# A change to a kernel

A Trainium2 kernel in raw Bass. Each change is traced through the code before it is run; then its result is given, and at the end why.

## The inputs

From the reference program:

~~~python
D_MODEL = 1024
BATCH = 1
SEQ = 4096
DEPTH = 1
CHUNK = 64
HEAD_DIM = 64
A_Q_HEADS = 8
A_KV_HEADS = 2
A_GROUP = A_Q_HEADS // A_KV_HEADS
A_WINDOW = 128
A_BACK_CHUNKS = A_WINDOW // CHUNK - 1
A_WIDTH = A_Q_HEADS * HEAD_DIM
A_KV_WIDTH = A_KV_HEADS * HEAD_DIM
B_HEADS = 8
B_BACK_CHUNKS = 8
B_MAX_REL = 128
B_WIDTH = B_HEADS * HEAD_DIM
N_BRANCHES = 2
ROT_DIM = HEAD_DIM // 4
ROPE_THETA = 500000.0
EPS = 1e-5
NEG_INF = -1e30
IN_SPLITS = [A_WIDTH, A_KV_WIDTH, A_KV_WIDTH, A_WIDTH,
             B_WIDTH, B_WIDTH, B_WIDTH, B_WIDTH,
             D_MODEL, D_MODEL]
IN_TOTAL = int(sum(IN_SPLITS))
kernel_name = "hybrid_swa_sink_chunked_relpos_block"
_drawn_inputs = setup_inputs
def setup_inputs(seed: int = 0) -> dict:
    key = jax.random.key(seed)
    ks = jax.random.split(key, 12)
    f32 = jnp.float32
    x = jax.random.normal(ks[0], (BATCH, SEQ, D_MODEL), f32)
    norm_g = 1.0 + 0.02 * jax.random.normal(ks[1], (DEPTH, D_MODEL), f32)
    w_in = jax.random.normal(ks[2], (DEPTH, D_MODEL, IN_TOTAL), f32) * D_MODEL ** -0.5
    a_sinks = 0.5 * jax.random.normal(ks[3], (DEPTH, A_Q_HEADS), f32)
    b_rel_bias = 0.1 * jax.random.normal(ks[4], (DEPTH, B_HEADS, 2 * B_MAX_REL + 1), f32)
    w_br_a = jax.random.normal(ks[5], (DEPTH, A_WIDTH, D_MODEL), f32) * A_WIDTH ** -0.5
    w_br_b = jax.random.normal(ks[6], (DEPTH, B_WIDTH, D_MODEL), f32) * B_WIDTH ** -0.5
    gate_bias = 0.02 * jax.random.normal(ks[7], (DEPTH, N_BRANCHES, D_MODEL), f32)
    w_out = jax.random.normal(ks[8], (DEPTH, D_MODEL, D_MODEL), f32) * D_MODEL ** -0.5
    final_g = 1.0 + 0.02 * jax.random.normal(ks[9], (D_MODEL,), f32)
    return {"x": x, "norm_g": norm_g, "w_in": w_in, "a_sinks": a_sinks,
            "b_rel_bias": b_rel_bias, "w_br_a": w_br_a, "w_br_b": w_br_b,
            "gate_bias": gate_bias, "w_out": w_out, "final_g": final_g}
def setup_inputs(seed=0):
    import zlib
    import numpy as np
    out = dict(_drawn_inputs(seed))
    spreads = {}
    factors = {'norm_g': 8.0, 'a_sinks': 8.0, 'b_rel_bias': 8.0, 'gate_bias': 8.0, 'final_g': 2.85}
    for name, (base, spread) in spreads.items():
        noise = np.random.default_rng([zlib.crc32(name.encode()), seed]).standard_normal(out[name].shape)
        drawn = base * np.exp(spread * noise) if base else spread * noise
        out[name] = __import__('jax').numpy.asarray(drawn.astype(out[name].dtype))
    for name, factor in factors.items():
        out[name] = (out[name] * factor).astype(out[name].dtype)
    return out
~~~

## The kernel

This version passes the check below. Parts that the changes do not touch are left out, as marked.

~~~python
import concourse.bass as bass
from concourse import mybir
import numpy as np
FP32 = mybir.dt.float32
FP32R = mybir.dt.float32r
BF16 = mybir.dt.bfloat16
ALU = mybir.AluOpType
ACT = mybir.ActivationFunctionType
AX = mybir.AxisListType
P = 128
D = 1024
KT = D // P
SEQ = 4096
BLK = 512
TT = BLK // P
NBLK = SEQ // BLK
HD = 64
PAIRS = 4
SETS = 2 * PAIRS
CHUNK = 64
A_KEYS = 2 * P
B_KEYS = 5 * P
B_HALF = B_KEYS // 2
BACK = B_KEYS // P - 1
NEG = -1e30
EPS = 1e-5
SCALE = HD ** -0.5
ORDER = [0, 4, 1, 5, 2, 6, 3, 7]
POS = {s: n for n, s in enumerate(ORDER)}
A_TURNS = [[(0, 0), (1, 0)], [(0, 1), (1, 1)], [(0, 2), (1, 2)], [(0, 3), (1, 3), (0, -1), (1, -1)]]
B_TURNS = [[(0, -1)], [(1, -1)], [(0, 0)], [(1, 0)], [(0, -2)], [(1, -2)], [(0, 1)], [(1, 1)],
           [(0, -3), (1, -3)], [(0, 2), (1, 2)], [(0, -4), (1, -4), (0, 3), (1, 3)]]
A_BURSTS = [[0], [1], [2], [3, -1]]
B_BURSTS = [[-1], [0], [-2], [1], [-3], [2], [-4, 3]]
A_OUT = (0, 1, 1, 0)
B_OUT = (0, 1, 0, 1, 0, 0, 1, 0, 0, 1, 0)
RING = 4
def turns_of(s):
    return A_TURNS if s < PAIRS else B_TURNS
def bursts_of(s):
    return A_BURSTS if s < PAIRS else B_BURSTS
# ... lines 42 to 65 left out
AHEAD = 3
HALVES = 2
O_TILES = KT // HALVES
V_BANK = 1
SQUARED_AT = (4, 5, 8, 10)
SPREAD_AT = 12
BROADCAST_AT = 17
NORMED_AT = 18
TILES = weight_tiles()
NW = len(TILES)
assert NW % 2 == 0 and len(set(TILES)) == NW
O_BANKED = 2
A_BEATS = "T0 F G T1 V0 F H D T2 V1 S0 F E0 T3 V2 F S1 V3 F E1 F F S2 F E2 F F S3 F E3 F"
B_BEATS = "F T0 F G T1 F H D T2 V0 F T3 F T4 V1 S0 F T5 E0 F T6 V2 S1 F T7 E1 F T8 V3 S2 F T9 E2 V4 S3 T10 F E3 V5 F V6"
BEATS_QUARTERS = 12
NORM_AFTER = 4
EARLY = 1
ROW_PARTS = 4
SPLIT_AT = (3, 1)
KEPT = range(PAIRS - 1, SETS)
QUARTERS = 4
def block_plan():
    plan = []
    def tile(name, n):
        i = TILES.index((name, n))
        return [[("mm", i, c)] for c in range(QUARTERS - 1)] + [[("mm", i, QUARTERS - 1), ("job", name, n)]]
    def tiles(first, last):
        return [g for t in TILES[TILES.index(first):TILES.index(last) + 1] for g in tile(*t)]
    q, v, k4 = tile("q", 0), tile("v", 0), tile("k", 4)
# ... lines 95 to 171 left out
        half, kk = divmod(e, O_TILES)
# ... lines 173 to 199 left out
PLAN = block_plan()
def check_plan():
    assert [step[1] for step in PLAN if step[:1] == ("mm",) and step[2] == 0] == list(range(NW))
USES_ACC = ("job", "turn_v", "rope_k", "rope", "norm")
check_plan()
def numbered(steps, kinds):
    return {step: n for n, step in enumerate(s for s in steps if s[0] in kinds)}
BRANCH = (("job", "ya"), ("job", "yb"))
JOB = numbered([s for s in PLAN if s[:2] not in BRANCH], USES_ACC)
NJOB = len(JOB)
def accumulators():
    where, used, tiles, open_ = {}, [0, 0], 0, False
    for step in PLAN:
        if step[0] == "mm" and TILES[step[1]][0] not in ("br", "o", "vt"):
            if step[2]:
                continue
            job_, bank_, open_ = ("job", *TILES[step[1]]), tiles % 2, True
            tiles += 1
        elif step[0] == "job" and step in JOB:
            open_ = False
            continue
        elif step[0] == "claim_o":
            job_, bank_ = step, step[1]
        elif step[0] == "claim_v":
            job_, bank_ = step, V_BANK
        elif step in JOB:
            job_, bank_ = step, (tiles - 1 - open_) % 2
        else:
            continue
        where[job_] = (bank_, used[bank_])
        used[bank_] += 1
    assert tiles % 2 == 0
    return where, used
WHERE, ON_BANK = accumulators()
ROPE_NO = numbered(PLAN, ("rope_k", "rope"))
NROPE = PAIRS + 1
KEEP_NO = numbered(PLAN, ("keep_k", "keep_v"))
NKEEP = len(KEEP_NO)
NUNIT = 2 * SETS * TT
NTILE = SETS * TT
def turn_table(first):
    no, on = {}, [0, 0]
    for step in PLAN:
        if step[0] == "turn_p" and segments(step[1], step[2], first):
            engine = (A_OUT if step[1] < PAIRS else B_OUT)[step[2]]
            on[engine] += 1
            no[step[1:]] = (len(no), engine, on[engine])
    assert len(no) % RING == 0
    return no, on
FIRST_TURN, FIRST_ON = turn_table(True)
TURN, TURN_ON = turn_table(False)
# ... lines 251 to 254 left out
def check_ring():
    for first, table in ((True, FIRST_TURN), (False, TURN)):
        done, at_ = {}, {}
        for i, step in enumerate(PLAN):
            if step[0] == "values":
                for turn in turns_for(step[1], step[2], first):
                    done[turn] = i
            elif step[0] == "turn_p":
                at_[step[1:]] = i
        order = list(table)
        for k, turn in enumerate(order):
            assert k < RING or done[order[k - RING]] < at_[turn], (first, turn)
check_ring()
def program(nc, x, x_t, w, near, far, sinks, norm_g, final_g, gate_b, rope_tab, perm, eye, out):
    off = [(nc.sbuf_base + 63) // 64 * 64]
    def at(name, shape, dt, offset):
        return nc.alloc_sbuf_tensor_at(name, shape, dt, offset=offset)
    def sb(name, shape, dt=FP32):
        size = int(np.prod(shape[1:])) * (2 if dt == BF16 else 4)
        here = off[0]
        off[0] += (size + 63) // 64 * 64
        return at(name, shape, dt, here)
    h_hi = sb("h_hi", [P, KT, BLK], FP32R)
    h_lo = sb("h_lo", [P, KT, BLK], FP32R)
    w_raw = [sb(f"w_raw{i}", [P, KT * P]) for i in range(2)]
    w_hi = [sb(f"w_hi{i}", [P, KT * P], FP32R) for i in range(2)]
    w_lo = [sb(f"w_lo{i}", [P, KT * P], FP32R) for i in range(2)]
    k_b = sb("k_b", [P, PAIRS, 2 * BLK])
    v_b = sb("v_b", [P, 2 * TT, PAIRS * P])
    k_a = sb("k_a", [P, P + BLK])
    v_a = sb("v_a", [P, 1 + TT, P])
    q_at = off[0]
    q = [sb(f"q{i}", [P, BLK]) for i in range(2)]
# ... lines 288 to 341 left out
    acc = [nc.alloc_psum_tensor(f"acc{i}", [P, BLK], FP32) for i in range(2)]
    sc = [nc.alloc_psum_tensor(f"sc{i}", [P, 2, BLK], FP32) for i in range(2)]
    ps_pt = nc.alloc_psum_tensor("ps_pt", [P, BLK], FP32)
    ps_o = nc.alloc_psum_tensor("ps_o", [P, BLK], FP32)
# ... lines 346 to 350 left out
    sem = nc.alloc_semaphore
# ... lines 352 to 355 left out
    w_in = [sem(f"w_in{i}") for i in range(2)]
    w_hi_done = sem("w_hi_done")
    w_split = sem("w_split")
    w_half_used = sem("w_half_used")
    acc_full = sem("acc_full")
    acc_free = [sem(f"acc_free{i}") for i in range(2)]
    y_full = sem("y_full")
# ... lines 363 to 395 left out
    m_hi_done = sem("m_hi_done")
    m_done = sem("m_done")
    kept = sem("kept")
    x_came = [sem(f"x_came{i}") for i in range(2)]
    x_ssq = sem("x_ssq")
    x_var = sem("x_var")
    x_rstd = sem("x_rstd")
# ... lines 403 to 411 left out
    zeroed = sem("zeroed")
    c_dve = sem("c_dve")
    N_CONSTS = 6
    ADDED = HALVES * TT - O_BANKED
    def x_tile(b, t):
        return rows[:, t, :] if isinstance(b, int) and b == 0 else x_in[t % 2][:, :]
    def xt_part(i):
        return slice(i * (KT // 2), (i + 1) * (KT // 2))
    def half_tile(half):
        return slice(half * (KT // 2) * P, (half + 1) * (KT // 2) * P)
    def split_at(step):
        half = SPLIT_AT.index(step[2])
        return step[1] + 2 - half, half
    def wait_full(eng, b, step):
        eng.wait_ge(acc_full, b * NJOB + (JOB[step] + 1))
    def wait_freed(eng, b, step):
        bank_, k = WHERE[step]
        eng.wait_ge(acc_free[bank_], b * ON_BANK[bank_] + (k + 1))
    def bank(step):
        return acc[WHERE[step][0]]
    def free(step):
        return acc_free[WHERE[step][0]]
    def tile_no(b, s, t):
        return b * NTILE + (POS[s] * TT + t)
# ... lines 436 to 443 left out
    def head_no(s, hh):
        return s + PAIRS * hh if s < PAIRS else 2 * (s - PAIRS) + hh
    def a_begin(first, t):
        return P if first and t == 0 else CHUNK
    def wait_tile_loaded(eng, b, n):
        eng.wait_ge(w_in[n % 2], 16 * (b * (NW // 2) + (n // 2 + 1)))
    def early_half(n):
        name, idx = TILES[n]
        return name != "br" and not (name == "o" and idx % O_TILES == O_TILES - 1)
    NEARLY = sum(early_half(n) for n in range(NW))
    def wait_tile_used(eng, b, n, half):
        if n < 0:
            b, n = b - 1, n + NW
        name, idx = TILES[n]
        if name == "br":
            eng.wait_ge(y_full, b * (2 * KT) + (2 * idx + half + 1))
        elif half == 0 and early_half(n):
            eng.wait_ge(w_half_used, b * NEARLY + (sum(early_half(i) for i in range(n)) + 1))
        elif name == "vt":
            eng.wait_ge(v_used, b * O_TILES + (idx + 1))
        elif name == "o":
            part_, kk = divmod(idx, O_TILES)
            if kk == O_TILES - 1:
                eng.wait_ge(o_full, b * (HALVES * TT) + TT * (part_ + 1))
            else:
                eng.wait_ge(o_used, b * (KT - HALVES) + (part_ * (O_TILES - 1) + kk + 1))
        else:
            wait_full(eng, b, ("job", name, idx))
# ... lines 472 to 479 left out
    def turn_wait(eng, b, turn):
        if isinstance(b, int) and b == 0:
            _, engine, n = FIRST_TURN[turn]
            eng.wait_ge(pt_out[engine], n)
        else:
            _, engine, n = TURN[turn]
            eng.wait_ge(pt_out[engine], b * TURN_ON[engine] + (n + FIRST_ON[engine] - TURN_ON[engine]))
    def ring(first, turn):
        return probs_t[(FIRST_TURN if first else TURN)[turn][0] % RING]
    def wait_kept(eng, b, kind, s):
        eng.wait_ge(kept, (b - 1) * NKEEP + (KEEP_NO[(kind, s)] + 1))
    def blocks(eng, body):
        body(0, True, False)
        with eng.Fori(1, NBLK - 1) as b:
            body(b, False, False)
        body(NBLK - 1, False, True)
    blk = nc.Block()
    with blk as block:
        @block.sync
        def _(sp):
            def load_w(b, n):
                if n >= NW:
                    b, n = b + 1, n - NW
                g = b * NW + n
                if not (isinstance(b, int) and g < 2):
                    sp.wait_ge(w_split, 2 * g - 2)
                sp.dma_start(w_raw[n % 2][:, :], w[n]).then_inc(w_in[n % 2], 16)
            def load_x(b, t):
                sp.dma_start(x_in[t % 2][:, :], x[bass.ds(b * BLK + t * P, P), :]).then_inc(x_came[t % 2], 16)
            def load_xt(b, i):
                sp.dma_start(xt[:, xt_part(i), :],
                             x_t[bass.ds(b, 1), :, xt_part(i), :].rearrange("a p k t -> (a p) k t")).then_inc(xt_in[i], 16)
            def load_rows(b, part_):
                c = slice(part_ * (D // ROW_PARTS), (part_ + 1) * (D // ROW_PARTS))
                sp.dma_start(rows[:, :, c],
                             x[bass.ds(b * BLK, BLK), c].rearrange("(t p) d -> p t d", p=P)).then_inc(rows_in[part_], 16)
            def store(b, t):
                sp.wait_ge(o_done, b * TT + (t + 1))
                sp.dma_start(out[bass.ds(b * BLK + t * P, P), :], rows[:, t, :]).then_inc(out_sent, 16)
            for t in range(TT):
                sp.dma_start(rows[:, t, :], x[t * P:(t + 1) * P, :]).then_inc(first_x_in[t], 16)
            sp.dma_start(g_in[:, :], norm_g).then_inc(norm_in, 16)
            sp.dma_start(ident[:, :], eye).then_inc(ident_in, 16)
            load_w(0, 0)
            for i in range(2):
                sp.dma_start(xt[:, xt_part(i), :], x_t[0][:, xt_part(i), :]).then_inc(xt_in[i], 16)
            load_w(0, 1)
            for dst, src in ((perm_raw[:, :], perm), (g_out[:, :], final_g), (bias[:, 0:8, :], near), (far_sb[:, :], far),
                             (sink_sb[:, :], sinks), (gb_raw[:, :], gate_b)):
                sp.dma_start(dst, src).then_inc(consts_in, 16)
            sp.dma_start(cs[:, :, :], rope_tab[0]).then_inc(cs_in, 16)
            def body(b, first, last):
                for step in PLAN:
                    if step[0] == "mm" and step[2] == 0 and not (last and step[1] + 2 >= NW):
                        load_w(b, step[1] + 2)
                    elif step == ("scores", ORDER[-1], 0) and not last:
                        sp.wait_ge(rope_done, (b + 1) * NROPE)
                        sp.dma_start(cs[:, :, :], rope_tab[bass.ds(b + 1, 1)].rearrange("a p c t -> (a p) c t")).then_inc(cs_in, 16)
                    elif step[0] == "fetch_x" and not last:
                        t = step[1]
                        if t == 0:
                            sp.wait_ge(y_full, b * (2 * KT) + 2 * KT)
                        elif t >= 2:
                            sp.wait_ge(x_ssq, (b + 1) * TT + (t - 1))
                        load_x(b + 1, t)
                    elif step[0] == "fetch_xt" and not last:
                        load_xt(b + 1, step[1])
                    elif step[0] == "fetch_rows":
                        if step[1] == 0:
                            sp.wait_ge(y_full, b * (2 * KT) + 2 * KT)
                        load_rows(b, step[1])
                    elif step[0] == "store" and not first:
                        store(b - 1, step[1])
            blocks(sp, body)
            for t in range(TT):
                store(NBLK - 1, t)
            sp.wait_ge(out_sent, 16 * TT * NBLK)
        @block.gpsimd
        def _(pool):
            def hold(semaphore, count):
                pool.wait_ge(semaphore, count)
                pool.sem_inc(pool_waited, 1)
            pool.memset(mhalf[:, :], -0.5).then_inc(zeroed, 1)
            pool.memset(k_a[:, 0:P], 0.0).then_inc(zeroed, 1)
            pool.memset(v_a[:, 0, :], 0.0).then_inc(zeroed, 1)
            pool.memset(k_b[:, :, 0:BLK], 0.0).then_inc(zeroed, 1)
            pool.memset(v_b[:, 0:TT, :], 0.0).then_inc(zeroed, 1)
            pool.wait_ge(zeroed, 5)
            def rsqrt(which, t, n, got, got_count, mid, done, count):
                hold(got, got_count)
                pool.tensor_scalar(var[:, which, t:t + n], ssq[:, which, t:t + n], 1.0 / D, EPS,
                                   ALU.mult, ALU.add).then_inc(mid, 1)
                hold(mid, count)
                pool.tensor_tensor(rstd[:, which, t:t + n], var[:, which, t:t + n], mhalf[:, 0:n],
                                   ALU.pow).then_inc(done, 1)
            def rsqrt_x(b):
                rsqrt(0, 0, TT, x_ssq, (b + 1) * TT, x_var, x_rstd, b + 1)
            def rsqrt_row(b, t):
                rsqrt(1, t, 1, o_ssq, b * TT + (t + 1), o_var, o_rstd, b * TT + (t + 1))
            def split_lo(b, n, half):
                if n >= NW:
                    b, n = b + 1, n - NW
                c = half_tile(half)
                pool.wait_ge(w_hi_done, b * (2 * NW) + (2 * n + half + 1))
                pool.tensor_tensor(w_lo[n % 2][:, c], w_raw[n % 2][:, c], w_hi[n % 2][:, c].bitcast(FP32),
                                   ALU.subtract).then_inc(w_split, 1)
            rsqrt_x(0)
            for half in range(3):
                split_lo(0, half // 2, half % 2)
            def body(b, first, last):
                for step in PLAN:
                    if step[0] == "mm" and step[2] in SPLIT_AT:
                        n, half = split_at(step)
                        if not (last and n >= NW):
                            split_lo(b, n, half)
                    elif step[0] == "keep_k" and not last:
                        s = step[1]
                        hold(scores_full, tile_no(b, s, TT - 1) + 1)
                        if s < PAIRS:
                            pool.tensor_copy(k_a[:, 0:P], k_a[:, BLK:BLK + P]).then_inc(kept, 1)
                        else:
                            pool.tensor_copy(k_b[:, s - PAIRS, 0:BLK], k_b[:, s - PAIRS, BLK:2 * BLK]).then_inc(kept, 1)
                    elif step[0] == "keep_v" and not last:
                        s = step[1]
                        hold(pair_valued, b * SETS + (POS[s] + 1))
                        if s < PAIRS:
                            pool.tensor_copy(v_a[:, 0, :], v_a[:, TT, :]).then_inc(kept, 1)
                        else:
                            c = (s - PAIRS) * P
                            pool.tensor_copy(v_b[:, 0:TT, c:c + P], v_b[:, TT:2 * TT, c:c + P]).then_inc(kept, 1)
                    elif step[0] == "next_rstd" and not last:
                        rsqrt_x(b + 1)
                    elif step[0] == "finish" and not first:
                        rsqrt_row(b - 1, step[1])
            blocks(pool, body)
            for t in range(TT):
                rsqrt_row(NBLK - 1, t)
        @block.tensor
        def _(pe):
            pe.wait_ge(ident_in, 16)
            def claim(b, step):
                bank_, k = WHERE[step]
                if not (isinstance(b, int) and b == 0 and k == 0):
                    pe.wait_ge(acc_free[bank_], b * ON_BANK[bank_] + k)
# ... lines 624 to 632 left out
            def turn_rstd(b):
                pe.wait_ge(x_spread, b + 1)
                if not (isinstance(b, int) and b == 0):
                    pe.wait_ge(rows_added, (b - 1) * ADDED + 1)
                for t in range(TT):
                    mm = pe.transpose(ps_rstd[:, t * P:(t + 1) * P], spread[:, t, :], ident[:, :])
                mm.then_inc(rstd_turned, 1)
            turn_rstd(0)
            pe.wait_ge(zeroed, 5)
            def token_products(b, n, c):
                half, kk = divmod(TILES[n][1], O_TILES)
                closing = kk == O_TILES - 1
                if c % 2 == 0:
                    pe.wait_ge(w_split, b * (2 * NW) + (2 * n + (2 if closing else c // 2 + 1)))
                    if half == 0:
                        pe.wait_ge(m_done, b * KT + (KT if closing else 2 * kk + c // 2 + 1))
                if half and kk == 0 and c == 0:
                    pe.wait_ge(ya_read, b * KT + KT)
                    pe.wait_ge(yb_read, b * KT + KT)
                if closing:
                    todo = [(c, j) for j in range(2)]
                else:
                    todo = [(2 * (c % 2) + i, c // 2) for i in range(2)]
                for t, j in todo:
                    k = 2 * kk + j
                    dst = ps_tok[half][t]
                    m_h, m_l = m_hi[:, k, t * P:(t + 1) * P], m_lo[:, k, t * P:(t + 1) * P]
                    hi = w_hi[n % 2][:, j * BLK:(j + 1) * BLK]
                    lo = w_lo[n % 2][:, j * BLK:(j + 1) * BLK]
                    pe.matmul(dst, m_h, hi, start=k == 0, stop=False)
                    pe.matmul(dst, m_h, lo, start=False, stop=False)
                    mm = pe.matmul(dst, m_l, hi, start=False, stop=k == KT - 1)
                if closing:
                    mm.then_inc(o_full, 1)
                elif c == 1:
                    mm.then_inc(w_half_used, 1)
                elif c == QUARTERS - 1:
                    mm.then_inc(o_used, 1)
            def value_columns(b, first, n, c):
                kk = TILES[n][1]
                if c % 2 == 0:
                    pe.wait_ge(w_split, b * (2 * NW) + (2 * n + c // 2 + 1))
                    pe.wait_ge(h_done, b * KT + (2 * kk + c // 2 + 1))
                if n == 0 and c == 0 and not first:
                    pe.wait_ge(rows_added, (b - 1) * ADDED + TT)
                j = c // 2
                k = 2 * kk + j
                for t in (2 * (c % 2), 2 * (c % 2) + 1):
                    dst = ps_v[t]
                    h_h, h_l = h_hi[:, k, t * P:(t + 1) * P], h_lo[:, k, t * P:(t + 1) * P]
                    hi = w_hi[n % 2][:, j * BLK:(j + 1) * BLK]
                    lo = w_lo[n % 2][:, j * BLK:(j + 1) * BLK]
                    pe.matmul(dst, h_h, hi, start=k == 0, stop=False)
                    pe.matmul(dst, h_h, lo, start=False, stop=False)
                    mm = pe.matmul(dst, h_l, hi, start=False, stop=k == KT - 1)
                if c == 1:
                    mm.then_inc(w_half_used, 1)
                elif c == QUARTERS - 1:
                    mm.then_inc(v_used, 1)
            def products(b, first, n, c):
# ... lines 693 to 702 left out
                elif c == 0 and not branch:
                    claim(b, ("job", name, idx))
                if c % 2 == 0:
                    pe.wait_ge(w_split, b * (2 * NW) + (2 * n + c // 2 + 1))
                if branch and idx == 0 and c % 2 == 0:
                    pe.wait_ge(y_done, b * SETS + (POS[PAIRS - 1] + 1, SETS)[c // 2])
                src_hi, src_lo = (y_hi, y_lo) if branch else (h_hi, h_lo)
                dst = ps_y[c // 2] if branch else bank(("job", name, idx))
                for k in (2 * c, 2 * c + 1):
                    hi = w_hi[n % 2][:, k * P:(k + 1) * P]
                    lo = w_lo[n % 2][:, k * P:(k + 1) * P]
                    begin = k == 0 or branch and k == 4
                    end = k == KT - 1 or branch and k == 3
                    pe.matmul(dst[:, :], hi, src_hi[:, k, :], start=begin, stop=False)
# ... lines 717 to 813 left out
            def body(b, first, last):
                for step in PLAN:
                    kind = step[0]
                    if kind == "mm":
                        products(b, first, step[1], step[2])
                    elif kind in ("rope", "rope_k"):
                        claim(b, step)
                        pe.wait_ge(rope_lo, b * NROPE + (ROPE_NO[step] + 1))
                        pe.matmul(bank(step)[:, :], perm_r[:, :], pre_hi[:, :], start=True, stop=False)
                        pe.matmul(bank(step)[:, :], perm_r[:, :], pre_lo[:, :], start=False,
                                  stop=True).then_inc(acc_full, 1)
                    elif kind == "scores":
                        scores(b, first, step[1], step[2])
                    elif kind == "turn_p":
                        turn_p(b, first, step[1], step[2])
                    elif kind == "values":
                        values(b, first, step[1], step[2])
                    elif kind == "turn_v":
                        claim_with(b, step, ("job", "v", step[1]))
                        turn_four(b, step, turned)
                    elif kind == "norm":
                        claim(b, step)
                        pe.wait_ge(rows_ready, b * SETS + (POS[step[1]] + 1))
                        turn_four(b, step, part)
                    elif kind in ("claim_o", "claim_v"):
                        claim(b, step)
                    elif kind == "next_spread" and not last:
                        turn_rstd(b + 1)
            blocks(pe, body)
        @block.scalar
        def _(act):
            def split_hi(b, n, half):
                if n >= NW:
                    b, n = b + 1, n - NW
                c = half_tile(half)
                wait_tile_loaded(act, b, n)
                if not (isinstance(b, int) and b == 0 and n < 2):
                    wait_tile_used(act, b, n - 2, half)
                act.activation(w_hi[n % 2][:, c], w_raw[n % 2][:, c], ACT.Copy).then_inc(w_hi_done, 1)
            def square_x(b, t):
                if isinstance(b, int) and b == 0:
                    act.wait_ge(first_x_in[t], 16)
                else:
                    act.wait_ge(x_came[t % 2], 16 * ((b - 1) * (TT // 2) + (t // 2 + 1)))
                if t:
                    act.wait_ge(x_ssq, b * TT + t)
                act.activation(junk[:, :], x_tile(b, t), ACT.Square,
                               accum_out=ssq[:, 0, t:t + 1]).then_inc(x_ssq, 1)
# ... lines 862 to 868 left out
            def h_part(b, k):
                act.wait_ge(x_normed, b * KT + (k + 1))
                act.activation(h_hi[:, k, :], xt[:, k, :], ACT.Copy).then_inc(h_hi_done, 1)
            for t in range(TT):
                square_x(0, t)
            for half in range(2):
                split_hi(0, 0, half)
            for k in range(KT):
                h_part(0, k)
            split_hi(0, 1, 0)
            def job_done(b, first, step):
                name, idx = step[1:]
                ps = bank(step)[:, :]
                wait_full(act, b, step)
                if name in ("k", "q") and idx < PAIRS:
                    no = ROPE_NO[("rope_k" if name == "k" else "rope", idx)]
                    if not (first and no == 0):
                        act.wait_ge(rope_done, b * NROPE + no)
                    act.activation(pre[:, :], ps, ACT.Copy,
                                   scale=SCALE if name == "q" else 1.0).then_inc(free(step), 1)
                    wait_freed(act, b, step)
                    act.activation(pre_hi[:, :], pre[:, :], ACT.Copy).then_inc(rope_hi, 1)
                elif name == "k":
                    if not first:
                        wait_kept(act, b, "keep_k", idx)
                    act.activation(k_b[:, idx - PAIRS, BLK:2 * BLK], ps, ACT.Copy).then_inc(free(step), 1)
                elif name == "q":
                    act.activation(q[POS[idx] % 2][:, :], ps, ACT.Copy, scale=SCALE).then_inc(free(step), 1)
                elif name == "v":
                    act.activation(turned[:, :], ps, ACT.Copy).then_inc(free(step), 1)
                elif name == "z":
                    act.activation(th[:, 0, :], ps, ACT.Tanh, scale=0.5).then_inc(z_tanh, 1)
                elif name in ("ga", "gb"):
                    i = ("ga", "gb").index(name)
                    if name == "ga" and idx == 0:
                        wait_freed(act, b, ("job", "z", ORDER[-1]))
                    act.activation(th[:, 2 * (idx % AHEAD) + i, :], ps, ACT.Tanh, scale=0.5,
                                   bias=gb_half[:, i * KT + idx:i * KT + idx + 1]).then_inc(free(step), 1)
            def body(b, first, last):
                for step in PLAN:
                    kind = step[0]
                    if kind == "mm" and step[2] in SPLIT_AT:
                        n, half = split_at(step)
                        if not (last and n >= NW):
                            split_hi(b, n, half)
                    elif kind == "v_out":
                        act.wait_ge(v_used, (b + 1) * O_TILES)
                        if not first:
                            wait_kept(act, b, "keep_v", SETS - 1)
                        for t in (0, 2):
                            act.activation(v_b[:, TT + t, :], ps_v[t], ACT.Copy).then_inc(v_out[0], 1)
                    elif kind == "merge_hi":
                        d = step[1]
                        act.wait_ge(m_whole, b * KT + (d + 1))
                        act.activation(m_hi[:, d, :], whole[:, :], ACT.Copy, scale=0.5).then_inc(m_hi_done, 1)
                    elif kind == "job" and step[1] not in ("ya", "yb"):
                        job_done(b, first, step)
                    elif kind == "exps":
                        s, t = step[1:]
                        for hh in range(2):
                            c = 2 * t + hh
                            act.wait_ge(neg_ready, unit(b, s, t, hh) + 1)
                            p_ = weights_of(s, hh, t)
                            if s >= PAIRS:
                                p_ = p_.rearrange("p (c k) -> p c k", c=2)
                            act.activation(p_, score_tile(s, hh, t), ACT.Exp, bias=negm[:, POS[s] % 2, c:c + 1],
                                           accum_out=sums[:, POS[s] % 2, c:c + 1]).then_inc(probs_ready, 1)
                    elif kind == "turn_p":
                        turn, parts = step[1:], segments(*step[1:], first)
                        if parts and TURN[turn][1] == 0:
                            n = sum(part_[3] for part_ in parts) * P
                            act.wait_ge(pt_full, turned_by(b, turn))
                            act.activation(ring(first, turn)[:, 0:n], ps_pt[:, 0:n], ACT.Copy).then_inc(pt_out[0], 1)
                    elif kind == "sink" and step[1] < PAIRS:
                        s = step[1]
                        nm = negm[:, POS[s] % 2, :].rearrange("p (t h) -> p h t", h=2)
                        es = esink[:, :].rearrange("p (t h) -> p h t", h=2)
                        for hh in range(2):
                            head = head_no(s, hh)
                            act.activation(es[:, hh, :], nm[:, hh, :], ACT.Exp,
                                           bias=sink_sb[:, head:head + 1]).then_inc(sink_exp, 1)
                    elif kind == "gate":
                        s = step[1]
                        act.wait_ge(y_whole, b * SETS + (POS[s] + 1))
                        if s == ORDER[0] and not first:
                            act.wait_ge(out_sent, b * (16 * TT))
                        act.activation(y_hi[:, s, :], whole[:, :], ACT.Copy).then_inc(y_hi_done, 1)
                    elif kind == "next_square" and not last:
                        square_x(b + 1, step[1])
                    elif kind == "next_h" and not last:
                        h_part(b + 1, step[1])
                    elif kind == "square" and not first:
                        square_row(b - 1, step[1])
# ... lines 962 to 1040 left out
            def job_done(b, first, step):
                name, idx = step[1:]
                if name == "z":
                    n = POS[idx]
                    dve.wait_ge(z_tanh, b * SETS + (n + 1))
                    if n >= 2:
                        wait_freed(dve, b, ("norm", ORDER[n - 2]))
                    elif n == 1 and not first:
                        dve.wait_ge(o_ssq, b * TT)
                    dve.scalar_tensor_tensor(out=z[n % 2][:, :], in0=th[:, 0, :], scalar=1.0,
                                             in1=bank(step)[:, :],
                                             op0=ALU.add, op1=ALU.mult).then_inc(free(step), 1)
                elif name in ("ya", "yb"):
                    i = ("ya", "yb").index(name)
                    wait_freed(dve, b, ("job", ("ga", "gb")[i], idx))
                    dve.wait_ge(y_full, b * (2 * KT) + (2 * idx + i + 1))
                    dst = (part, gate)[i]
                    dve.scalar_tensor_tensor(out=dst[:, :], in0=th[:, 2 * (idx % AHEAD) + i, :], scalar=1.0,
                                             in1=ps_y[i],
                                             op0=ALU.add, op1=ALU.mult).then_inc((ya_read, yb_read)[i], 1)
                    if i:
                        dve.wait_ge(ya_read, b * KT + (idx + 1))
                        dve.wait_ge(yb_read, b * KT + (idx + 1))
                        dve.tensor_tensor(whole[:, :], part[:, :], gate[:, :], ALU.add).then_inc(m_whole, 1)
# ... lines 1065 to 1167 left out
    half = rot // 2
# ... lines 1169 to 1172 left out
    perm = np.zeros((P, P), np.float32)
# ... lines 1174 to 1182 left out
def kernel(x, norm_g, w_in, a_sinks, b_rel_bias, w_br_a, w_br_b, gate_bias, w_out, final_g):
    import concourse.bacc as bacc
    from concourse.bass_utils import run_bass_kernel_spmd
    x, norm_g, w_in, a_sinks, b_rel_bias, w_br_a, w_br_b, gate_bias, w_out, final_g = (
        np.asarray(a) for a in (x, norm_g, w_in, a_sinks, b_rel_bias, w_br_a, w_br_b, gate_bias, w_out, final_g))
# ... lines 1188 to 1217 left out
    near = np.ascontiguousarray(b_rel_bias[0][:, np.clip(dist, -P, P) + P].transpose(1, 0, 2))
    far = np.ascontiguousarray(np.broadcast_to(b_rel_bias[0][:, 2 * P], (P, 8)))
    rope_tab, perm = rope_tables()
# ... lines 1221 to 1229 left out
    nc = bacc.Bacc("TRN2", target_bir_lowering=False, num_devices=1)
    args = {n: nc.dram_tensor(n, a.shape, mybir.dt.from_np(a.dtype), kind="ExternalInput").ap()
            for n, a in arrays.items()}
    args["out"] = nc.dram_tensor("out", (SEQ, D), FP32, kind="ExternalOutput").ap()
    program(nc, **args)
    r = run_bass_kernel_spmd(nc, [arrays], core_ids=[0])
    return r.results[0]["out"].reshape(1, SEQ, D)
~~~

## The check

Each version is built for the chip and then run in the instruction-level simulator with its race detector on. The run must end, and the outputs must be finite and agree with the reference within bounds. A version can fail by a data race, a semaphore race, a deadlock, NaN or inf, wrong values, a read of memory that it has not written, or a refusal by the build. The simulator fills memory that was never written with NaN and refuses most reads of bytes that still belong to an earlier tile.

## Change 1, to the kernel above

~~~diff
--- before.py
+++ after.py
@@ -82,6 +82,7 @@
 EARLY = 1
 ROW_PARTS = 4
 SPLIT_AT = (3, 1)
+LOAD_AT = (2, 0)
 KEPT = range(PAIRS - 1, SETS)
 QUARTERS = 4
 def block_plan():
@@ -233,8 +234,9 @@
 WHERE, ON_BANK = accumulators()
 ROPE_NO = numbered(PLAN, ("rope_k", "rope"))
 NROPE = PAIRS + 1
-KEEP_NO = numbered(PLAN, ("keep_k", "keep_v"))
+KEEP_NO = numbered([s for s in PLAN if s[0] == "keep_k" or s == ("keep_v", PAIRS - 1)], ("keep_k", "keep_v"))
 NKEEP = len(KEEP_NO)
+VALUES_NO = numbered([s for s in PLAN if s[0] == "keep_v" and s[1] >= PAIRS], ("keep_v",))
 NUNIT = 2 * SETS * TT
 NTILE = SETS * TT
 def turn_table(first):
@@ -265,7 +267,7 @@
         for k, turn in enumerate(order):
             assert k < RING or done[order[k - RING]] < at_[turn], (first, turn)
 check_ring()
-def program(nc, x, x_t, w, near, far, sinks, norm_g, final_g, gate_b, rope_tab, perm, eye, out):
+def program(nc, x, x_t, w, w_kept, near, far, sinks, norm_g, final_g, gate_b, rope_tab, perm, eye, out):
     off = [(nc.sbuf_base + 63) // 64 * 64]
     def at(name, shape, dt, offset):
         return nc.alloc_sbuf_tensor_at(name, shape, dt, offset=offset)
@@ -276,11 +278,11 @@
         return at(name, shape, dt, here)
     h_hi = sb("h_hi", [P, KT, BLK], FP32R)
     h_lo = sb("h_lo", [P, KT, BLK], FP32R)
-    w_raw = [sb(f"w_raw{i}", [P, KT * P]) for i in range(2)]
-    w_hi = [sb(f"w_hi{i}", [P, KT * P], FP32R) for i in range(2)]
-    w_lo = [sb(f"w_lo{i}", [P, KT * P], FP32R) for i in range(2)]
+    w_tile = [sb(f"w_tile{i}", [P, 2, 2, BLK], FP32R) for i in range(2)]
     k_b = sb("k_b", [P, PAIRS, 2 * BLK])
+    v_b_at = off[0]
     v_b = sb("v_b", [P, 2 * TT, PAIRS * P])
+    w_raw = [at(f"w_raw{i}", [P, KT * P], FP32, v_b_at + 4 * KT * P * i) for i in range(2)]
     k_a = sb("k_a", [P, P + BLK])
     v_a = sb("v_a", [P, 1 + TT, P])
     q_at = off[0]
@@ -356,6 +358,8 @@
     w_in = [sem(f"w_in{i}") for i in range(2)]
     w_hi_done = sem("w_hi_done")
     w_split = sem("w_split")
+    w_stored = [sem(f"w_stored{i}") for i in range(4)]
+    w_here = [sem(f"w_here{i}") for i in range(4)]
     w_half_used = sem("w_half_used")
     acc_full = sem("acc_full")
     acc_free = [sem(f"acc_free{i}") for i in range(2)]
@@ -396,6 +400,7 @@
     m_hi_done = sem("m_hi_done")
     m_done = sem("m_done")
     kept = sem("kept")
+    values_kept = sem("values_kept")
     x_came = [sem(f"x_came{i}") for i in range(2)]
     x_ssq = sem("x_ssq")
     x_var = sem("x_var")
@@ -418,7 +423,21 @@
     def xt_part(i):
         return slice(i * (KT // 2), (i + 1) * (KT // 2))
     def half_tile(half):
-        return slice(half * (KT // 2) * P, (half + 1) * (KT // 2) * P)
+        return slice(half * BLK, (half + 1) * BLK)
+    def w_hi(n, half):
+        return w_tile[n % 2][:, half, 0, :]
+    def w_lo(n, half):
+        return w_tile[n % 2][:, half, 1, :]
+    def w_slot(n, half):
+        return n % 2 * 2 + half
+    def w_row(n, k):
+        c = slice(k % TT * P, (k % TT + 1) * P)
+        return w_hi(n, k // TT)[:, c], w_lo(n, k // TT)[:, c]
+    def wait_weights(eng, b, n, half):
+        if isinstance(b, int) and b == 0:
+            eng.wait_ge(w_split, 2 * n + half + 1)
+        else:
+            eng.wait_ge(w_here[w_slot(n, half)], b * (8 * NW) + (16 * (n // 2 + 1) - 8 * NW))
     def split_at(step):
         half = SPLIT_AT.index(step[2])
         return step[1] + 2 - half, half
@@ -445,8 +464,6 @@
         return s + PAIRS * hh if s < PAIRS else 2 * (s - PAIRS) + hh
     def a_begin(first, t):
         return P if first and t == 0 else CHUNK
-    def wait_tile_loaded(eng, b, n):
-        eng.wait_ge(w_in[n % 2], 16 * (b * (NW // 2) + (n // 2 + 1)))
     def early_half(n):
         name, idx = TILES[n]
         return name != "br" and not (name == "o" and idx % O_TILES == O_TILES - 1)
@@ -487,7 +504,10 @@
     def ring(first, turn):
         return probs_t[(FIRST_TURN if first else TURN)[turn][0] % RING]
     def wait_kept(eng, b, kind, s):
-        eng.wait_ge(kept, (b - 1) * NKEEP + (KEEP_NO[(kind, s)] + 1))
+        if kind == "keep_v" and s >= PAIRS:
+            eng.wait_ge(values_kept, (b - 1) * PAIRS + (VALUES_NO[(kind, s)] + 1))
+        else:
+            eng.wait_ge(kept, (b - 1) * NKEEP + (KEEP_NO[(kind, s)] + 1))
     def blocks(eng, body):
         body(0, True, False)
         with eng.Fori(1, NBLK - 1) as b:
@@ -497,13 +517,25 @@
     with blk as block:
         @block.sync
         def _(sp):
-            def load_w(b, n):
+            def load_raw(n):
+                if n >= 2:
+                    sp.wait_ge(w_split, 2 * n - 2)
+                sp.dma_start(w_raw[n % 2][:, :], w[n]).then_inc(w_in[n % 2], 16)
+            def store_split(n):
+                for half in range(2):
+                    sp.wait_ge(w_split, 2 * n + half + 1)
+                    sp.dma_start(w_kept[n, :, half, :, :],
+                                 w_tile[n % 2][:, half, :, :].bitcast(FP32)).then_inc(w_stored[w_slot(n, half)], 16)
+            def load_split(b, n, half):
                 if n >= NW:
-                    b, n = b + 1, n - NW
-                g = b * NW + n
-                if not (isinstance(b, int) and g < 2):
-                    sp.wait_ge(w_split, 2 * g - 2)
-                sp.dma_start(w_raw[n % 2][:, :], w[n]).then_inc(w_in[n % 2], 16)
+                    wait_tile_used(sp, b, n - 2, half)
+                    if isinstance(b, int) and b == 0:
+                        sp.wait_ge(w_stored[w_slot(n, half)], 16 * (NW // 2))
+                    n -= NW
+                else:
+                    wait_tile_used(sp, b, n - 2, half)
+                sp.dma_start(w_tile[n % 2][:, half, :, :].bitcast(FP32),
+                             w_kept[n, :, half, :, :]).then_inc(w_here[w_slot(n, half)], 16)
             def load_x(b, t):
                 sp.dma_start(x_in[t % 2][:, :], x[bass.ds(b * BLK + t * P, P), :]).then_inc(x_came[t % 2], 16)
             def load_xt(b, i):
@@ -520,18 +552,24 @@
                 sp.dma_start(rows[:, t, :], x[t * P:(t + 1) * P, :]).then_inc(first_x_in[t], 16)
             sp.dma_start(g_in[:, :], norm_g).then_inc(norm_in, 16)
             sp.dma_start(ident[:, :], eye).then_inc(ident_in, 16)
-            load_w(0, 0)
+            load_raw(0)
             for i in range(2):
                 sp.dma_start(xt[:, xt_part(i), :], x_t[0][:, xt_part(i), :]).then_inc(xt_in[i], 16)
-            load_w(0, 1)
+            load_raw(1)
             for dst, src in ((perm_raw[:, :], perm), (g_out[:, :], final_g), (bias[:, 0:8, :], near), (far_sb[:, :], far),
                              (sink_sb[:, :], sinks), (gb_raw[:, :], gate_b)):
                 sp.dma_start(dst, src).then_inc(consts_in, 16)
             sp.dma_start(cs[:, :, :], rope_tab[0]).then_inc(cs_in, 16)
             def body(b, first, last):
                 for step in PLAN:
-                    if step[0] == "mm" and step[2] == 0 and not (last and step[1] + 2 >= NW):
-                        load_w(b, step[1] + 2)
+                    if step[0] == "mm" and step[2] == 0 and first:
+                        store_split(step[1])
+                        if step[1] + 2 < NW:
+                            load_raw(step[1] + 2)
+                    if step[0] == "mm" and step[2] in LOAD_AT:
+                        n = step[1] + (2 if step[2] else 1)
+                        if n >= NW and not last or n >= 2 and not first:
+                            load_split(b, n, 0 if step[2] else 1)
                     elif step == ("scores", ORDER[-1], 0) and not last:
                         sp.wait_ge(rope_done, (b + 1) * NROPE)
                         sp.dma_start(cs[:, :, :], rope_tab[bass.ds(b + 1, 1)].rearrange("a p c t -> (a p) c t")).then_inc(cs_in, 16)
@@ -563,8 +601,7 @@
             pool.memset(k_a[:, 0:P], 0.0).then_inc(zeroed, 1)
             pool.memset(v_a[:, 0, :], 0.0).then_inc(zeroed, 1)
             pool.memset(k_b[:, :, 0:BLK], 0.0).then_inc(zeroed, 1)
-            pool.memset(v_b[:, 0:TT, :], 0.0).then_inc(zeroed, 1)
-            pool.wait_ge(zeroed, 5)
+            pool.wait_ge(zeroed, 4)
             def rsqrt(which, t, n, got, got_count, mid, done, count):
                 hold(got, got_count)
                 pool.tensor_scalar(var[:, which, t:t + n], ssq[:, which, t:t + n], 1.0 / D, EPS,
@@ -576,22 +613,22 @@
                 rsqrt(0, 0, TT, x_ssq, (b + 1) * TT, x_var, x_rstd, b + 1)
             def rsqrt_row(b, t):
                 rsqrt(1, t, 1, o_ssq, b * TT + (t + 1), o_var, o_rstd, b * TT + (t + 1))
-            def split_lo(b, n, half):
-                if n >= NW:
-                    b, n = b + 1, n - NW
-                c = half_tile(half)
-                pool.wait_ge(w_hi_done, b * (2 * NW) + (2 * n + half + 1))
-                pool.tensor_tensor(w_lo[n % 2][:, c], w_raw[n % 2][:, c], w_hi[n % 2][:, c].bitcast(FP32),
+            def split_lo(n, half):
+                pool.wait_ge(w_hi_done, 2 * n + half + 1)
+                pool.tensor_tensor(w_lo(n, half), w_raw[n % 2][:, half_tile(half)], w_hi(n, half).bitcast(FP32),
                                    ALU.subtract).then_inc(w_split, 1)
+            def keep_values(s):
+                c = (s - PAIRS) * P
+                pool.tensor_copy(v_b[:, 0:TT, c:c + P], v_b[:, TT:2 * TT, c:c + P]).then_inc(values_kept, 1)
             rsqrt_x(0)
             for half in range(3):
-                split_lo(0, half // 2, half % 2)
+                split_lo(half // 2, half % 2)
             def body(b, first, last):
                 for step in PLAN:
-                    if step[0] == "mm" and step[2] in SPLIT_AT:
+                    if step[0] == "mm" and step[2] in SPLIT_AT and first:
                         n, half = split_at(step)
-                        if not (last and n >= NW):
-                            split_lo(b, n, half)
+                        if n < NW:
+                            split_lo(n, half)
                     elif step[0] == "keep_k" and not last:
                         s = step[1]
                         hold(scores_full, tile_no(b, s, TT - 1) + 1)
@@ -604,13 +641,17 @@
                         hold(pair_valued, b * SETS + (POS[s] + 1))
                         if s < PAIRS:
                             pool.tensor_copy(v_a[:, 0, :], v_a[:, TT, :]).then_inc(kept, 1)
-                        else:
-                            c = (s - PAIRS) * P
-                            pool.tensor_copy(v_b[:, 0:TT, c:c + P], v_b[:, TT:2 * TT, c:c + P]).then_inc(kept, 1)
+                        elif not first:
+                            keep_values(s)
                     elif step[0] == "next_rstd" and not last:
                         rsqrt_x(b + 1)
                     elif step[0] == "finish" and not first:
                         rsqrt_row(b - 1, step[1])
+                if first:
+                    pool.wait_ge(w_split, 2 * NW)
+                    for s in ORDER:
+                        if s >= PAIRS:
+                            keep_values(s)
             blocks(pool, body)
             for t in range(TT):
                 rsqrt_row(NBLK - 1, t)
@@ -638,12 +679,13 @@
                     mm = pe.transpose(ps_rstd[:, t * P:(t + 1) * P], spread[:, t, :], ident[:, :])
                 mm.then_inc(rstd_turned, 1)
             turn_rstd(0)
-            pe.wait_ge(zeroed, 5)
+            pe.wait_ge(zeroed, 4)
             def token_products(b, n, c):
                 half, kk = divmod(TILES[n][1], O_TILES)
                 closing = kk == O_TILES - 1
                 if c % 2 == 0:
-                    pe.wait_ge(w_split, b * (2 * NW) + (2 * n + (2 if closing else c // 2 + 1)))
+                    for j in range(2) if closing and c == 0 else () if closing else (c // 2,):
+                        wait_weights(pe, b, n, j)
                     if half == 0:
                         pe.wait_ge(m_done, b * KT + (KT if closing else 2 * kk + c // 2 + 1))
                 if half and kk == 0 and c == 0:
@@ -657,8 +699,7 @@
                     k = 2 * kk + j
                     dst = ps_tok[half][t]
                     m_h, m_l = m_hi[:, k, t * P:(t + 1) * P], m_lo[:, k, t * P:(t + 1) * P]
-                    hi = w_hi[n % 2][:, j * BLK:(j + 1) * BLK]
-                    lo = w_lo[n % 2][:, j * BLK:(j + 1) * BLK]
+                    hi, lo = w_hi(n, j), w_lo(n, j)
                     pe.matmul(dst, m_h, hi, start=k == 0, stop=False)
                     pe.matmul(dst, m_h, lo, start=False, stop=False)
                     mm = pe.matmul(dst, m_l, hi, start=False, stop=k == KT - 1)
@@ -671,7 +712,7 @@
             def value_columns(b, first, n, c):
                 kk = TILES[n][1]
                 if c % 2 == 0:
-                    pe.wait_ge(w_split, b * (2 * NW) + (2 * n + c // 2 + 1))
+                    wait_weights(pe, b, n, c // 2)
                     pe.wait_ge(h_done, b * KT + (2 * kk + c // 2 + 1))
                 if n == 0 and c == 0 and not first:
                     pe.wait_ge(rows_added, (b - 1) * ADDED + TT)
@@ -680,8 +721,7 @@
                 for t in (2 * (c % 2), 2 * (c % 2) + 1):
                     dst = ps_v[t]
                     h_h, h_l = h_hi[:, k, t * P:(t + 1) * P], h_lo[:, k, t * P:(t + 1) * P]
-                    hi = w_hi[n % 2][:, j * BLK:(j + 1) * BLK]
-                    lo = w_lo[n % 2][:, j * BLK:(j + 1) * BLK]
+                    hi, lo = w_hi(n, j), w_lo(n, j)
                     pe.matmul(dst, h_h, hi, start=k == 0, stop=False)
                     pe.matmul(dst, h_h, lo, start=False, stop=False)
                     mm = pe.matmul(dst, h_l, hi, start=False, stop=k == KT - 1)
@@ -703,14 +743,13 @@
                 elif c == 0 and not branch:
                     claim(b, ("job", name, idx))
                 if c % 2 == 0:
-                    pe.wait_ge(w_split, b * (2 * NW) + (2 * n + c // 2 + 1))
+                    wait_weights(pe, b, n, c // 2)
                 if branch and idx == 0 and c % 2 == 0:
                     pe.wait_ge(y_done, b * SETS + (POS[PAIRS - 1] + 1, SETS)[c // 2])
                 src_hi, src_lo = (y_hi, y_lo) if branch else (h_hi, h_lo)
                 dst = ps_y[c // 2] if branch else bank(("job", name, idx))
                 for k in (2 * c, 2 * c + 1):
-                    hi = w_hi[n % 2][:, k * P:(k + 1) * P]
-                    lo = w_lo[n % 2][:, k * P:(k + 1) * P]
+                    hi, lo = w_row(n, k)
                     begin = k == 0 or branch and k == 4
                     end = k == KT - 1 or branch and k == 3
                     pe.matmul(dst[:, :], hi, src_hi[:, k, :], start=begin, stop=False)
@@ -842,14 +881,12 @@
             blocks(pe, body)
         @block.scalar
         def _(act):
-            def split_hi(b, n, half):
-                if n >= NW:
-                    b, n = b + 1, n - NW
-                c = half_tile(half)
-                wait_tile_loaded(act, b, n)
-                if not (isinstance(b, int) and b == 0 and n < 2):
-                    wait_tile_used(act, b, n - 2, half)
-                act.activation(w_hi[n % 2][:, c], w_raw[n % 2][:, c], ACT.Copy).then_inc(w_hi_done, 1)
+            def split_hi(n, half):
+                act.wait_ge(w_in[n % 2], 16 * (n // 2 + 1))
+                if n >= 2:
+                    wait_tile_used(act, 0, n - 2, half)
+                    act.wait_ge(w_stored[w_slot(n, half)], 16 * (n // 2))
+                act.activation(w_hi(n, half), w_raw[n % 2][:, half_tile(half)], ACT.Copy).then_inc(w_hi_done, 1)
             def square_x(b, t):
                 if isinstance(b, int) and b == 0:
                     act.wait_ge(first_x_in[t], 16)
@@ -872,10 +909,10 @@
             for t in range(TT):
                 square_x(0, t)
             for half in range(2):
-                split_hi(0, 0, half)
+                split_hi(0, half)
             for k in range(KT):
                 h_part(0, k)
-            split_hi(0, 1, 0)
+            split_hi(1, 0)
             def job_done(b, first, step):
                 name, idx = step[1:]
                 ps = bank(step)[:, :]
@@ -907,10 +944,10 @@
             def body(b, first, last):
                 for step in PLAN:
                     kind = step[0]
-                    if kind == "mm" and step[2] in SPLIT_AT:
+                    if kind == "mm" and step[2] in SPLIT_AT and first:
                         n, half = split_at(step)
-                        if not (last and n >= NW):
-                            split_hi(b, n, half)
+                        if n < NW:
+                            split_hi(n, half)
                     elif kind == "v_out":
                         act.wait_ge(v_used, (b + 1) * O_TILES)
                         if not first:
@@ -1230,6 +1267,7 @@
     nc = bacc.Bacc("TRN2", target_bir_lowering=False, num_devices=1)
     args = {n: nc.dram_tensor(n, a.shape, mybir.dt.from_np(a.dtype), kind="ExternalInput").ap()
             for n, a in arrays.items()}
+    args["w_kept"] = nc.dram_tensor("w_kept", (NW, P, 2, 2, BLK), FP32, kind="Internal").ap()
     args["out"] = nc.dram_tensor("out", (SEQ, D), FP32, kind="ExternalOutput").ap()
     program(nc, **args)
     r = run_bass_kernel_spmd(nc, [arrays], core_ids=[0])
~~~

### Trace

1. The diff, hunk by hunk.
- `LOAD_AT = (2, 0)` is added.
- `KEEP_NO` drops the B sets' `keep_v`; `VALUES_NO` numbers them.
- `program` gains `w_kept`.
- `w_hi`/`w_lo` become `w_tile[2]`, shape [P,2,2,BLK]; `w_raw[i]` is laid over `v_b` at `v_b_at + 4096*i`.
- New semaphores: `w_stored[4]`, `w_here[4]`, `values_kept`.
- New helpers `w_hi`, `w_lo`, `w_slot`, `w_row`, `wait_weights`; `wait_tile_loaded` goes.
- `wait_kept` uses `values_kept` for B values.
- Sync: `load_raw`, `store_split`, `load_split` replace `load_w`.
- GpSimd: the memset of `v_b[:, 0:TT, :]` goes, `zeroed` 5 becomes 4, `split_lo` runs in block 0 only, `keep_values` is deferred in block 0.
- PE: `zeroed` 4, `wait_weights`, new weight views.
- ScalarE: `split_hi` runs in block 0 only and waits on `w_stored`.
- `w_kept` is an Internal DRAM tensor (NW,P,2,2,BLK).

2. Space and alias. Old weight buffers: six of 4096 bytes, 24 KiB. New: two `w_tile` of 2·2·512·4 = 8192 bytes, 16 KiB, so the total shrinks. A `v_b` row is 512·4 = 2048 bytes; rows 0..3 are bytes 0..8191, exactly `w_raw0` and `w_raw1`. The `v_out` writes go to `v_b[:, TT + t, :]`, above the alias.

3. Shapes. `half_tile` was (KT//2)·P = 512 = BLK, unchanged. `w_row(n, 5)` gives half 1, columns 128:256, old columns 640:768. `token_products` takes `w_hi(n, j)`, old columns j·512. Both DMAs use `.bitcast(FP32)` on the SBUF side, so the dtypes match; the Trainium skill, DMA: Bandwidth & Descriptors, confines casting DMAs to GpSimd, and none is asked for here. Whether the build accepts DMA-written bytes as FP32R matmul operands, the Trainium skill does not say.

4. Is the unzeroed `v_b[:, 0:TT]` read in block 0? `values` and `segments` are left out. The printed lines show that `segments(..., first)` and `turns_for(..., first)` depend on `first`, and that `FIRST_TURN` is a separate table that omits turns with no parts. `B_TURNS` begins with whole turns of negative index, such as `[(0, -1)]`. The printed lines do not show which entries are dropped, so this stays open.

5. Block 0 split chain. `split_at`: at (m, c=1) the split is (m+1, half 1); at (m, c=3) it is (m+2, half 0). With the prologue (0,0), (0,1), (1,0), half (n,h) is number 2n+h+1 on both `w_hi_done` and `w_split`. The last, (NW-1,1), comes at m = NW-2, and `n < NW` cuts the rest, so `w_split` ends at 2·NW. `load_raw(n)` waits for 2n-2, both lo halves of tile n-2, each of which waited on its `w_hi_done`. The old readers of `w_raw[n%2]` are finished before the reload.

6. Stores. `store_split(m)` at (m,0) waits 2m+1 and 2m+2, then reads `w_tile[m%2]`. `split_hi(n,h)` overwrites after `w_stored[slot] >= 16*(n//2)`: n=2 needs 16 (tile 0), n=3 needs 16 (tile 1), n=4 needs 32. The lo write follows through `w_hi_done`. The next store on a slot needs the next split, which needed this store complete, so each semaphore has one DMA in flight.

7. Can that chain deadlock? Sync at (m,0) needs split (m,1). ScalarE issues it at (m-1,1), needing the store of tile m-2 and load of tile m, both issued by sync at (m-2,0). `load_raw(m+2)` then waits 2m+2, already met. ScalarE at (m,3) needs store (m,0) and load m+2, both issued at (m,0). The old `load_w` waited on the same 2m+2 at the same step, so sync blocks no later than the value it needs is produced. No cycle forms.

8. `load_split` schedule. c=2 loads (m+2, half 0); c=0 loads (m+1, half 1). In block 0 only n ≥ NW passes: (NW,0) at m=NW-2, (NW,1) at (NW-1,0), (NW+1,0) at (NW-1,2). These become next-block halves (0,0), (0,1), (1,0). The remaining half (1,1) must come from the next block's step ("mm", 0, 0): there `n = 0 + 1 = 1`. The test `n >= NW and not last or n >= 2 and not first` is false for n=1 in every block. The only other source of half 1 with n = NW+1 would be m = NW, which does not exist. Is half (1,1) ever loaded? It is not.

9. Counts on `w_here`. The wait is 16·((b-1)·NW/2 + n//2 + 1), assuming NW/2 loads per block per slot. Slots 0, 1, 2 fit: block 1 tile 0 needs 16 on slots 0 and 1, supplied from block 0; tile 1 half 0 needs 16 on slot 2. Slot 3 (odd n, half 1) gets nothing in block 0, and in block 1 its first load is (3,1), issued at step (2,0).

10. Follow PE in block 1. Tile 1 waits `w_here[3] >= 16` at c=2 (at c=0 were it a closing tile), before finishing the tile. Sync reaches step (2,0): `load_split(1, 3, 1)` first runs `wait_tile_used(sp, b, 1, 1)`. With half = 1 the early branch is skipped; the wait is on `v_used`, `acc_full`, `y_full`, `o_used` or `o_full` by tile name. For "vt", `v_used` rises at `c == QUARTERS - 1`, after the c=2 wait. For any name the signal marks the use of tile 1's second half, which needs those weights. PE waits for slot 3, sync waits for PE before the only DMA that raises slot 3. No other line increments `w_here[3]`. This cycle holds on every schedule.

11. Cross-block loads. `load_split(0, NW, 0)` waits for tile NW-2 used and `w_stored[0] >= 16*(NW//2)`, all stores on that slot, including tile 0's `w_kept` write. Slot 1 is likewise covered at (NW-1,0), slot 2 at (NW-1,2), its store issued at (NW-1,0). These close on the `w_stored` line.

12. Kept counts. `KEPT` is 3..7, so `VALUES_NO` has PAIRS = 4 entries. Block 0's deferred copies run after `pool.wait_ge(w_split, 2 * NW)`, when all `w_raw` loads and reads are finished, and the earlier `hold(pair_valued, ...)` lines still stand. ScalarE's `wait_kept(act, b, "keep_v", 7)` needs 4 at b=1 if set 7 is last, as in `ORDER`. PE's and VectorE's calls are left out. `zeroed` has four increments for waits of 4; any left-out wait on 5 cannot be seen.

13. Weighing. The missing load of half (1,1) gives a certain cycle early in block 1 (steps 8 to 10). Ahead of it lie only possible faults: a block-0 read of `v_b[:, 0:TT]` under the alias (step 4), or a build refusal over the bitcast DMA (step 3), neither shown by printed lines. The run should complete block 0 and then hang at tile 1 of block 1.

Verdict before the run: it deadlocks (chance of passing: 2 in 100).

### Result

The version deadlocked.

~~~text
DeadlockException: Deadlock detected!
simulate(): machine quiescent with 5 timeline(s) still parked — deadlock:
  Core 0: SP waits for PE, PE waits for SP.
  The program has branches, so an instruction said to be still to come may never run.
  Core 0: SP is stuck at I-523 (DMACopy, kernel.py:537): v_used (Sem132) is 5 and must be >= 6. PE I-3972 (Matmult, kernel.py:727) adds 1 on each pass of its loop, and PE is stuck in that loop at I-3991; 7 more instructions would add to it.
  Core 0: PE is stuck at I-3991 (RegisterAlu, just before kernel.py:725): w_here3 (Sem118) is 0 and must be >= 16. SP I-523 (DMACopy, kernel.py:537) would add 16, but SP is stuck at it; 55 more instructions would add to it.
  Core 0: DVE is stuck at I-11816 (EventSemaphore, just before kernel.py:1146): v_used (Sem132) is 5 and must be >= 8. PE I-3972 (Matmult, kernel.py:727) adds 1 on each pass of its loop, and PE is stuck in that loop at I-3991; 7 more instructions would add to it.
  Core 0: PL is stuck at I-1680 (EventSemaphore, just before kernel.py:638): scores_full (Sem137) is 32 and must be >= 40. PE I-4232 (Matmult, kernel.py:788) would add 1, but comes 180 instructions after I-3991, where PE is stuck; 63 more instructions would add to it.
  Core 0: ACT is stuck at I-9916 (RegisterAlu, just before kernel.py:956): v_used (Sem132) is 5 and must be >= 8. PE I-3972 (Matmult, kernel.py:727) adds 1 on each pass of its loop, and PE is stuck in that loop at I-3991; 7 more instructions would add to it.
~~~

## Trying a fix

Steps 8 to 10 found it: PE holds at `w_here3` 0 against 16 for tile 1's second half, while SP's load of (3,1) needs `v_used` 6 and sees 5. A repair must issue (1,1) at block step (0,0) and drop surplus last-block loads; this patch also waits until `w_stored[3]` has counted every store.

~~~diff
--- before.py
+++ after.py
@@ -528,11 +528,8 @@
                                  w_tile[n % 2][:, half, :, :].bitcast(FP32)).then_inc(w_stored[w_slot(n, half)], 16)
             def load_split(b, n, half):
-                if n >= NW:
-                    wait_tile_used(sp, b, n - 2, half)
-                    if isinstance(b, int) and b == 0:
-                        sp.wait_ge(w_stored[w_slot(n, half)], 16 * (NW // 2))
-                    n -= NW
-                else:
-                    wait_tile_used(sp, b, n - 2, half)
+                wait_tile_used(sp, b, n - 2, half)
+                if n == 1 or isinstance(b, int) and b == 0:
+                    sp.wait_ge(w_stored[w_slot(n, half)], 16 * (NW // 2))
+                n %= NW
                 sp.dma_start(w_tile[n % 2][:, half, :, :].bitcast(FP32),
                              w_kept[n, :, half, :, :]).then_inc(w_here[w_slot(n, half)], 16)
@@ -569,5 +566,5 @@
                     if step[0] == "mm" and step[2] in LOAD_AT:
                         n = step[1] + (2 if step[2] else 1)
-                        if n >= NW and not last or n >= 2 and not first:
+                        if not (last if n >= NW else first):
                             load_split(b, n, 0 if step[2] else 1)
                     elif step == ("scores", ORDER[-1], 0) and not last:
~~~

Slot 3 now gets `NW // 2` loads in each block after block 0, as `wait_weights` counts. The load of (1,1) waits for tile `NW - 1` of the previous block, which PE finishes without it, and for all slot 3 stores, so it cannot overwrite bytes a store still reads. The last block loads nothing surplus. What remains is a fault hidden behind block 1, likely in left-out uses of `v_b` or the kept counts. Chance of passing: 82 in 100.

The patched version passed the check.

The run confirms that every `w_here` wait is now met, and that the run ends with correct values and no race reported; it was not run on a chip. The patch cures the fault and keeps the whole change. "drop surplus last-block loads" is not something a repair "must" do: those loads had no part in the hang. Nor must (1,1) be issued at step (0,0): sync has to issue it before any wait of its own that PE can meet only with it. Neither that hunk nor the `w_stored` wait for n = 1 was tested alone. After block 1 that wait is already met.

## Why change 1 failed

The rule comes from the code: `wait_weights` counts NW/2 loads per slot per block, so the steps that issue loads must cover every half of every tile that PE uses from block 1 on. Before the change, `load_w` fetched whole tiles at one distance, two ahead, after loading tiles 0 and 1 up front, so no half could be missed.

A chip would hang too: the Trainium skill, Debugging Trainium Hangs, lists unsatisfiable semaphore waits as a cause of hangs.

The trace in hindsight. Steps 8 to 10 decided it and hold.

Step 11 covered the loads that block 0 issues, on slots 0 to 2. Sync had no wait on `w_stored[3]` for the last store of that slot, which reads the bytes that the load of (1,1) overwrites; the patched version adds one. Step 8 did not examine the last block, where the old test let through loads with n ≥ NW that nothing uses.

Steps 4 and 12 rested on left-out lines (`values`, `segments`, the calls of `wait_kept`). The build accepted step 3's bitcast DMA. The patched version keeps it and step 4's alias of `w_raw` over `v_b`, so both doubts are settled for the check only.

To carry over. When a prefetch schedule loads different halves at different distances ahead and carries across a loop boundary, list every (tile, half) the consumer waits for in the first looped block and find the step whose condition issues it. Check too that each slot's first reload is ordered after the last store that reads it.
